# A change to a kernel

A Trainium2 kernel in raw Bass. Each change is traced through the code before it is run; then its result is given, and at the end why.

## The inputs

From the reference program:

~~~python
D_MODEL = 1024
BATCH = 1
SEQ = 512
DEPTH = 1
CHUNK = 64
N_MEM = 256
EPS = 1e-6
ROPE_THETA = 10000.0
NEG = -1e30
A_HEADS = 4
A_DK = 64
A_DV = 2 * A_DK
A_QK_W = A_HEADS * 2 * A_DK
A_WIDTH = A_HEADS * A_DV
Q_BLOCK = 128
B_HEADS = 8
B_DH = 64
B_WIDTH = B_HEADS * B_DH
B_LEFT_CHUNKS = 8
B_MAX_REL = 256
X_HEADS = 4
X_DH = D_MODEL // X_HEADS
D_FF = -(-(8 * D_MODEL) // (3 * 256)) * 256
OFF_QA = 0
OFF_KA = OFF_QA + A_QK_W
OFF_VA = OFF_KA + A_QK_W
OFF_QB = OFF_VA + A_WIDTH
OFF_KB = OFF_QB + B_WIDTH
OFF_VB = OFF_KB + B_WIDTH
OFF_GA = OFF_VB + B_WIDTH
OFF_GB = OFF_GA + D_MODEL
IN_COLS = OFF_GB + D_MODEL
GRID_W = 64
CTX_LEN = 256
D_HYENA = 512
D_GLA = D_MODEL - D_HYENA
GLA_HEADS = 4
GLA_DK = D_GLA // 2
GLA_DV = D_GLA
GLA_HEAD_DK = GLA_DK // GLA_HEADS
GLA_HEAD_DV = GLA_DV // GLA_HEADS
GATE_RANK = 16
GATE_NORMALIZER = 16.0
GLA_CHUNK = 64
SHORT_CONV = 3
FILTER_EMB = 33
FILTER_BANDS = (FILTER_EMB - 1) // 2
FILTER_HIDDEN = 64
FAST_DECAY_PCT = 0.3
def setup_inputs(seed=0):
    out = dict(first_inputs(seed))
    for name, value in second_inputs(seed + 1).items():
        if name != "x":
            out[name + "_2"] = value
    return out
def setup_inputs(seed=0):
    import zlib
    import numpy as np
    out = dict(_drawn_inputs(seed))
    spreads = {}
    factors = {'lam_k1': 3.595,
     'lam_q2': 3.807,
     'rel_bias': 8.0,
     'norm_cross_g': 8.0,
     'norm_mem_g': 6.595,
     'ctx_2': 3.68,
     'c_ctx_2': 4.791,
     'conv_b_2': 3.777,
     'gk_b_fwd_2': 8.0,
     'gk_w_bwd_2': 3.787,
     'gk_b_bwd_2': 8.0,
     'gla_norm_2': 8.0,
     'norm_ffn_g': 5.65,
     'norm_mlp_2': 3.799}
    for name, (base, spread) in spreads.items():
        noise = np.random.default_rng([zlib.crc32(name.encode()), seed]).standard_normal(out[name].shape)
        drawn = base * np.exp(spread * noise) if base else spread * noise
        out[name] = __import__('jax').numpy.asarray(drawn.astype(out[name].dtype))
    for name, factor in factors.items():
        out[name] = (out[name] * factor).astype(out[name].dtype)
    return out
~~~

## The kernel

This version passes the check below. Parts that the changes do not touch are left out, as marked.

~~~python
import collections
from contextlib import ExitStack
import concourse.bass as bass
import numpy as np
from concourse import mybir
ALU = mybir.AluOpType
ACT = mybir.ActivationFunctionType
AX = mybir.AxisListType
F32 = mybir.dt.float32
F32R = mybir.dt.float32r
P = 128
D = 1024
DT = D // P
S = 512
ST = S // P
MEM = 256
# ... lines 17 to 19 left out
NCH = S // CHUNK
A_HEADS, A_DK = 4, 64
B_HEADS, B_DH = 8, 64
X_HEADS = 4
D_FF = 2816
FT = D_FF // P
# ... lines 26 to 30 left out
HT = D_HY // P
# ... lines 32 to 49 left out
SLOTS = 3
ADA_SETS = 4
# ... lines 52 to 55 left out
SLAB_KT = 8
# ... lines 57 to 61 left out
VEC_AT, _at = {}, 0
for _name, _n in VEC_ROWS:
    VEC_AT[_name] = _at
    _at += _n
VECS = _at
VEC_SPLIT = VEC_AT["b_ada_2"]
class Stage:
    def __init__(self, name, n, kt, source, ring=(0, 1, 2), wide=False, gives=None):
        self.name, self.n, self.kt, self.source, self.ring = name, n, kt, source, ring
        self.wide = wide
        self.gives = gives or (lambda i: True)
class Unit:
    def __init__(self, stage, i, u):
        self.stage, self.i, self.u = stage, i, u
        self.slot, self.turn = u % SLOTS, u // SLOTS
        self.out = self.bank = self.free = None
class Own:
    def __init__(self, eng, sem):
        self.eng, self.sem, self.n = eng, sem, 0
    def mark(self, ins):
        ins.then_inc(self.sem, 1)
        self.n += 1
    def settle(self):
        self.eng.wait_ge(self.sem, self.n)
    def step(self, ins):
        self.mark(ins)
        self.settle()
def build(nc, t, out):
    ctx = ExitStack()
    with ctx:
# ... lines 92 to 99 left out
        def sem(name):
            return ctx.enter_context(nc.semaphore(name))
        raw = [place(f"raw{i}", [P, SLAB_KT, P]) for i in range(SLOTS)]
        WH = [place(f"WH{i}", [P, SLAB_KT, P], F32R) for i in range(SLOTS)]
        WL = [place(f"WL{i}", [P, SLAB_KT, P], F32R) for i in range(SLOTS)]
# ... lines 105 to 111 left out
        acc = place("acc", [P, S])
        tmp_at = top[0]
        tmp = [place(f"tmp{i}", [P, S]) for i in range(4)]
        ident = place("ident", [P, P])
        ones = place("ones", [P, P])
        vec = place("vec", [P, VECS])
        cS = place("cS", [P, DT, 2])
        mod = place("mod", [P, 48, 2])
        gain = place("gain", [P, 4, DT])
# ... lines 121 to 146 left out
        mod_rows = hz("mod_rows", 0, [16 * ADA_SETS, P])
# ... lines 148 to 177 left out
        fH = z("fH", 0, [P, FT, S], F32R)
        fL = z("fL", 44, [P, FT, S], F32R)
        ctxtok = z("ctxtok", 88, [P, 2, D])
        ctxT = z("ctxT", 96, [P, DT, MEM])
        ctx_sq = z("ctx_sq", 44, [P, D])
        rc = z("rc", 88, [P, MEM])
        acc2 = z("acc2", 89, [P, S])
        r2 = z("r2", 91, [P, S])
        abH = z("abH", 0, [P, 2, HT, S], F32R)
# ... lines 187 to 195 left out
        ab = [hz(f"ab{i}", 21 + 2 * i, [P, S]) for i in range(2)]
        hb = [hz(f"hb{i}", 25 + 2 * i, [P, S]) for i in range(2)]
        ab2 = [hz(f"ab2{i}", kb, [P, S]) for i, kb in enumerate((29, 19))]
        nsum = z("nsum", 91, [P, S])
        cH = z("cH", 0, [P, DT, MEM], F32R)
        cL = z("cL", 8, [P, DT, MEM], F32R)
# ... lines 202 to 217 left out
        last = z("last", 105, [P, 4, NCH])
# ... lines 219 to 242 left out
        ps = ctx.enter_context(nc.psum_tensor("ps", [P, 8, S], F32))
        def bank(i, n=S, m=P):
            return ps[0:m, i, 0:n]
# ... lines 246 to 248 left out
        def columns(w, k0=0, kt=DT, c0=0):
            v = w.rearrange("(k p) n -> p k n", p=P)[:, k0:k0 + kt, :]
            return lambda i: v[:, :, (i + c0) * P:(i + c0 + 1) * P]
# ... lines 252 to 261 left out
        gu = t["w_gate_up"][0].rearrange("(k p) n -> p k n", p=P)
# ... lines 263 to 267 left out
        stages = [
            Stage("ra", 4, DT, row_pairs(w_in, 0), (0, 1, 2, 5), True),
            Stage("rb", 4, DT, columns(w_in, c0=4), (6, 0, 1, 2)),
            Stage("va", 4, DT, row_pairs(w_in, 8 * P), (3, 4, 7, 5), True),
            Stage("vb", 4, DT, row_pairs(w_in, 20 * P), (0, 1, 2, 6), True),
            Stage("qkb", 8, DT, columns(w_in, c0=12), (0, 1)),
            Stage("gate", 16, DT, columns(w_in, c0=24), (0, 1)),
            Stage("up", 16, 4, pairs(up_a, up_b)),
            Stage("out", 8, DT, columns(t["w_out"][0]), (1, 2, 0)),
            Stage("mk", 8, DT, columns(w_ckv)),
            Stage("mv", 8, DT, row_pairs(w_ckv, 8 * P), (3, 4, 5, 6), True, lambda i: i % 4 >= 2),
            Stage("cq", 8, DT, columns(t["w_cq"][0]), (0, 1)),
# ... lines 280 to 286 stand in the diff
            Stage("ogp", 4, DT, columns(w_in2, c0=20), (0, 1)),
            Stage("grp", 1, DT, lambda i: gates_slab, (2,)),
            Stage("kp", 2, DT, columns(w_in2, c0=14), (2, 0)),
            Stage("vp", 4, DT, row_pairs(w_in2, 16 * P), (1, 4, 0, 3), True),
            Stage("hyp", 12, DT, columns(w_in2), (1, 0)),
            Stage("uu", 8, 4, columns(t["k_dft"], kt=4), (5, 6, 3, 4, 2, 7, 0, 1)),
            Stage("inv", 2, 8, lambda i: t["k_inv"][i], (5, 6)),
            Stage("wo", 8, DT, columns(t["w_out_2"][0])),
        ] + [Stage(f"m1_{q}", 8, DT, columns(w_m1, c0=8 * q)) for q in (0, 1)] + [
            Stage("m2_0", 8, DT, columns(w_m2, 0)),
            Stage("m1_2", 8, DT, columns(w_m1, c0=16)),
            Stage("m2_1", 8, DT, columns(w_m2, 8)),
            Stage("m1_3", 8, DT, columns(w_m1, c0=24)),
            Stage("m2_2", 8, DT, columns(w_m2, 16)),
            Stage("m2_3", 8, DT, columns(w_m2, 24)),
        ]
        st = {s_.name: s_ for s_ in stages}
        order = []
        for s_ in stages:
            if s_.name == "hyp":
# ... lines 307 to 313 stand in the diff
        outs, in_bank, made = 0, {}, collections.Counter()
        parts = [Stage("sa", HT, 2, None), Stage("sb", HT, 2, None, (1, 2, 0))]
        for un in U_:
            if not un.stage.gives(un.i):
                continue
            made_here = [un]
            if un.stage.name == "sp":
                made_here = [Unit(parts[un.i], i, un.u) for i in range(HT)]
            for one in made_here:
                at[one.stage.name, one.i] = one
                one.out, one.bank = outs, one.stage.ring[made[one.stage.name] % len(one.stage.ring)]
                made[one.stage.name] += 1
# ... lines 326 to 331 stand in the diff
            return at[name, 0].u
        def first_out(name):
            return at[name, 0].out
        width = lambda s_: 2 * RANK if s_.name == "grp" else P
# ... lines 336 to 339 left out
        slab_in = [sem(f"slab_in{i}") for i in range(SLOTS)]
        high_done = sem("high_done")
        low_done = sem("low_done")
        unit_done = sem("unit_done")
        bank_free = sem("bank_free")
        res = {n: sem("res_" + n) for n in
# ... lines 346 to 351 left out
        vec_t, x_t, x_sq, x_c, x_acc, stat_sum, stat_v, stat_r = (
            sem(n) for n in ("vec_t", "x_t", "x_sq", "x_c", "x_acc", "stat_sum",
                             "stat_v", "stat_r"))
        row_kept = sem("row_kept")
# ... lines 356 to 360 left out
        ada_done, mod_mm = sem("ada_done"), sem("mod_mm")
        ada_in = [sem(f"ada_in{i}") for i in range(4)]
        row_out, ada_v = sem("row_out"), sem("ada_v")
        scored, maxed, exped, normed, turned, kept, pv_done = (
            {k: sem(f"{n}_{k}") for k in ("ab", "c")} for n in
# ... lines 366 to 371 left out
        y_ok, silu_done, side_in, own_v, own_a, mod_ok = (
            sem(n) for n in ("y_ok", "silu_done", "side_in", "own_v", "own_a", "mod_ok"))
# ... lines 374 to 376 left out
        gate_in, gate_h, gate_ok = (sem("gate_" + n) for n in ("in", "high", "ok"))
# ... lines 378 to 382 left out
        res_sq = {n: sem("square_" + n) for n in ("out", "co", "dn2", "wo", "m2_3")}
        md_t, md_h, md_ok = (sem(n) for n in ("md_t", "md_h", "md_ok"))
        g_mm, g_y, g_ln, g_cum, g_ex, g_arg, g_qk, g_done = (
            sem("gla_" + n) for n in ("mm", "y", "ln", "cum", "ex", "arg", "qk", "done"))
# ... lines 387 to 390 left out
        ab_done, ab_sq, ab_h, ab_l, nsum_ok, filter_norm_ok = (
            sem(n) for n in ("ab_done", "ab_sq", "ab_h", "ab_l", "nsum_ok", "filter_norm_ok"))
# ... lines 393 to 398 left out
        STATS = ["x", "mem", "cross", "ffn", "ctx", "mix2_early", "mix2", "mlp2_early", "mlp2", "fin2_early", "fin2"]
        stat_no = {n: i for i, n in enumerate(STATS)}
# ... lines 401 to 438 left out
        FILL = [(at[name, i], p) for name, i in WEAVE for p in ((0, 1) if name == "hyp" else (None,))]
# ... lines 440 to 443 left out
        def ended_at(s_):
            un, part = FILL[s_ - 1] if 0 < s_ <= len(FILL) else (None, 0)
# ... lines 446 to 451 left out
        def fetch_ada(eng, h):
            at_col, k0 = ada_block(h) * S, h % 2 * (DT // 2)
# ... lines 454 to 459 left out
        def _(sp):
# ... lines 461 to 468 left out
            def load(lo, hi):
                for un in U_[lo:hi]:
                    if un.u >= SLOTS:
                        sp.wait_ge(low_done, un.u - (SLOTS - 1))
                    s_ = un.stage
                    dst = wide(raw[un.slot]) if s_.wide else raw[un.slot][:, 0:s_.kt, 0:width(s_)]
                    sp.dma_start(dst, s_.source(un.i)).then_inc(slab_in[un.slot], 16)
# ... lines 476 to 495 left out
            sp.wait_ge(unit_done, first_u("up"))
# ... lines 497 to 507 left out
            sp.wait_ge(md_ok, 2 * DT)
# ... lines 509 to 519 left out
        def _(pool):
            pool.memset(ones[:], 1.0).then_inc(const_in, 1)
            for un in U_:
                s_, n = un.stage, width(un.stage)
                pool.wait_ge(high_done, un.u + 1)
                if s_.name == "grp":
                    pool.tensor_tensor(quarters(WH[un.slot])[:, :, 3, :], raw[un.slot][:, :, 0:n],
                                       quarters(WH[un.slot].bitcast(F32))[:, :, 0, :], ALU.subtract).then_inc(low_done, 1)
                else:
# ... lines 529 to 535 stand in the diff
                if un is at["qp", 0]:
                    pool.memset(gate_raw[:], 0.0).then_inc(const_in, 1)
                for n, (name, i, one, two, less, both) in enumerate(UNFOLD):
                    if un is at[name, i]:
                        if n == 0:
                            pool.wait_ge(bank_free, at["sb", 3].out + 1)
                        pool.tensor_tensor(spec[:, less, :], spec[:, one, :], spec[:, two, :], ALU.subtract).then_inc(const_in, 1)
                        pool.wait_ge(const_in, CONSTS_IN + 2 * n + 1)
                        pool.tensor_tensor(spec[:, both, :], spec[:, one, :], spec[:, two, :], ALU.add).then_inc(const_in, 1)
# ... lines 545 to 552 left out
        def _(act):
            own = Own(act, own_a)
            def high(u):
                if u >= len(U_):
                    return
                un = U_[u]
                act.wait_ge(slab_in[un.slot], un.turn * 16 + 16)
                if u >= SLOTS:
                    act.wait_ge(unit_done, u - SLOTS + 1)
                s_, n = un.stage, width(un.stage)
                if s_.name == "grp":
                    act.activation(quarters(WH[un.slot])[:, :, 0:3, :], three(raw[un.slot]), ACT.Copy).then_inc(high_done, 1)
                    return
                act.activation(WH[un.slot][:, 0:s_.kt, 0:n], raw[un.slot][:, 0:s_.kt, 0:n],
                               ACT.Copy).then_inc(high_done, 1)
            def follow(name, after=None, lo=0):
                for i in range(lo, st[name].n):
                    high(at[name, i].u + SLOTS)
                    if after:
                        after(at[name, i])
            def prep_tile(n0, k, dst):
                act.wait_ge(x_t, n0 + k + 1)
                act.activation(dst, bank(3 + k % 2, MEM), ACT.Copy).then_inc(x_c, 1)
            def side_square(src, squares, c, n):
                act.activation(squares[:], src, ACT.Square, accum_out=tok_r[:, c:c + 1]).then_inc(x_sq, 1)
                act.wait_ge(x_sq, n)
            def side_root(name, c):
                act.wait_ge(stat_v, stat_no[name] + 1)
                act.activation(tok_r[:, c:c + 2], tok_r[:, c:c + 2], ACT.Sqrt).then_inc(tok_rr, 1)
            def side_keep(name, dst):
                act.wait_ge(stat_sum, stat_no[name] + 1)
                act.activation(dst[:], bank(6, MEM), ACT.Copy).then_inc(stat_r, 1)
            def root_table():
                own.step(act.activation(warm[:], ones[:, 0:1], ACT.Sqrt))
            def stat(name, dst, n=S):
                root_table()
                act.wait_ge(stat_v, stat_no[name] + 1)
                act.activation(dst[:, 0:n], tmp[3][:, 0:n], ACT.Sqrt).then_inc(stat_r, 1)
            def squared(un, g=None, second=None):
                name, i = un.stage.name, un.i
                act.wait_ge(bank_free, un.out + 1)
                if i >= 2:
                    act.wait_ge(res[name], i if g else i - 1)
                act.activation(tmp[i % 2][:], x[:, i, :], ACT.Square).then_inc(res_sq[name], 1)
                if second:
                    act.activation(tmp[2 + i % 2][:], x[:, i, :], ACT.Square, scale=vcol(second, i)).then_inc(res_sq[name], 1)
                if g:
                    act.activation(hH[:, i, :], x[:, i, :], ACT.Identity, scale=vcol(g, i)).then_inc(res_high[name], 1)
# ... lines 601 to 650 left out
            def exp_ab(g):
# ... lines 652 to 654 left out
                if kind == "a":
                    if n >= 4:
                        act.wait_ge(turned["ab"], g - 3)
                    for c in range(2):
                        ins = act.activation(pA[n % 4][:, c, 0:nk], bank(3 + 2 * (n % 2) + c, nk), ACT.Exp,
                                             bias=tiny[:, k + c:k + c + 1], scale=A_DK ** -0.5,
                                             accum_out=tiny[:, 8 + k + c:9 + k + c])
                else:
                    ins = act.activation(pB[n % 4][:, 0:nk], pB[n % 4][:, 0:nk], ACT.Exp,
                                         bias=tiny[:, k:k + 1], scale=1.0, accum_out=tiny[:, 8 + k:9 + k])
# ... lines 665 to 676 left out
            for g in range(STEPS):
                if g < AB:
                    exp_ab(g)
                un, part = half_at(g)
# ... lines 681 to 758 left out
            def keep_c(m):
# ... lines 760 to 763 left out
                act.activation(pcH[h % 2][:, :, qt * P:(qt + 1) * P],
                               bank(7, MEM).rearrange("p (t c) -> p t c", c=P), ACT.Copy).then_inc(turn_high, 1)
# ... lines 766 to 773 left out
            act.wait_ge(stat_r, stat_no["cross"] + 1)
# ... lines 775 to 794 left out
            def keep_rows(m):
                if m:
                    act.wait_ge(row_out, 16 * m)
                act.wait_ge(ada_done, m + 1)
                act.activation(rows[:], bank(5), ACT.Copy).then_inc(row_kept, 1)
                act.wait_ge(row_kept, m + 1)
                act.dma_start(mod_dram[4 * m:4 * m + 4, :], rows[0:97:32, :]).then_inc(row_out, 16)
            for i in range(2 * FT):
# ... lines 803 to 807 left out
                else:
                    act.wait_ge(prod_ok, i // 2 + 1)
                    act.activation(fH[:, i // 2, :], bank(un.bank), ACT.Copy).then_inc(f_high, 1)
# ... lines 811 to 813 left out
                if i == 3:
                    side_keep("ctx", rc)
                if i - 1 in ADA_SUMS_AT:
                    keep_rows(ADA_SUMS_AT.index(i - 1))
                if i == 34:
                    act.dma_start(zT[:], t["k_z"]).then_inc(filt_in, 16)
                    act.dma_start(fw[0:EMB, 0, :], t["filt_w1_2"][0]).then_inc(filt_in, 16)
                    act.dma_start(fw[:, 1, :], t["filt_w2_2"][0]).then_inc(filt_in, 16)
                    act.dma_start(fw[:, 2, :], t["filt_w3_2"][0]).then_inc(filt_in, 16)
# ... lines 823 to 830 stand in the diff
                    act.wait_ge(f_arg, i // 2)
                    act.activation(fh[(i // 2 - 1) % 2][:], ft[0][:], ACT.Sin).then_inc(f_sin, 1)
                if i == 2:
                    for e in range(2):
                        act.dma_start(fout[HID * e:HID * e + HID, :], t["filt_wout_2"][0][:, e * D_HY:(e + 1) * D_HY]).then_inc(filt_in, 16)
# ... lines 836 to 860 stand in the diff
                else:
                    high(un.u + SLOTS)
                act.activation(dst, bank(un.bank), ACT.Copy).then_inc(bank_free, 1)
            shift_1 = lambda k: mod[:, k, 0:1]
            root_table()
            act.wait_ge(bank_free, at["dn2", 7].out + 1)
            for i in range(3):
                keep_spec(at["sa", i], spec[:, i, :])
            act.wait_ge(stat_v, stat_no["mix2"] + 1)
            act.activation(tok_r[:, 0:8], tok_r[:, 0:8], ACT.Sqrt).then_inc(tok_rr, 1)
            keep_spec(at["sa", 3], spec[:, 3, :])
            for i, some in enumerate(((0, 1), (2,), (3,), (4, 5, 6, 7))):
# ... lines 873 to 878 left out
            def soft(g):
# ... lines 880 to 883 left out
                act.activation(a[:], a[:], ACT.Ln, bias=ones[:, 0:1]).then_inc(g_ln, 1)
# ... lines 885 to 900 left out
            def keep_kend(g):
                act.wait_ge(kend_mm, g + 1)
                act.activation(kendT[g][:], bank(7).rearrange("p (t c) -> p t c", c=P), ACT.Copy)
                act.activation(kendcT[g][:], bank(2, MEM).rearrange("p (t c) -> p t c", c=P), ACT.Copy).then_inc(kend_kept, 1)
            def conv_middle(un):
# ... lines 906 to 912 left out
                act.activation(dst, bank(un.bank), ACT.Identity, scale=vcol("conv_w_2", 12 + tile),
                               bias=vcol("conv_b_2", tile)).then_inc(conv_t, 1)
            def keep_o(j):
                act.wait_ge(o_mm, 2 * j + 2)
                for h in (2 * j, 2 * j + 1):
                    act.activation(o2[h % 2][:], bank(O_BANK[h]), ACT.Square).then_inc(o_sq, 1)
# ... lines 919 to 991 left out
            def hidden_high(q):
                def one(un):
# ... lines 994 to 1015 left out
        def _(pe):
# ... lines 1017 to 1027 left out
            def token_sums(src, c0, b=7):
                for tt in range(ST):
                    ins = pe.matmul(ps[:, b, c0 + tt:c0 + tt + 1], src[:, tt * P:(tt + 1) * P], ones[:, 0:1],
                                    start=True, stop=True, skip_group_check=True)
                return ins
# ... lines 1033 to 1036 left out
            def unit(un, rh, rl, n=S, m=P, extra=None):
                pe.wait_ge(high_done, un.u + 1)
                if un.free:
                    pe.wait_ge(bank_free, un.free)
                for dst, rh_, rl_, n_ in [(bank(un.bank, n, m), rh, rl, n)] + ([extra(un)] if extra else []):
                    k, kt = 0, un.stage.kt
                    for w, a in ((WH, rh_), (WH, rl_), (WL, rh_)):
                        if w is WL:
                            pe.wait_ge(low_done, un.u + 1)
                        for q in range(kt):
                            ins = pe.matmul(dst, w[un.slot][:, q, 0:m], a[:, q, :], start=(k == 0), stop=(k == 3 * kt - 1))
                            k += 1
                ins.then_inc(unit_done, 1)
# ... lines 1050 to 1167 left out
            def values(name, parts, lo=0):
                for c in range(4):
                    un = at[name, lo + c]
                    wh, wl = wide(WH[un.slot]), wide(WL[un.slot])
                    if c == 0 and name != "vp":
                        free = max(at[name, lo + i].free or 0 for i in range(4))
# ... lines 1174 to 1269 left out
            for g in range(STEPS):
# ... lines 1271 to 1280 left out
                un, part = half_at(g)
# ... lines 1282 to 1408 left out
            def filter_out(tt):
                if tt == 0:
                    pe.wait_ge(filt_in, 16 * 15)
                pe.wait_ge(f_sin, 3)
                if tt >= 2:
                    pe.wait_ge(ab_done, tt - 1)
                for o in range(2):
                    for j in range(2):
                        rows = slice(HID * j, HID * j + HID)
                        ins = pe.matmul(ps[64 * o:64 * o + 64, (3, 6)[tt % 2] + j, :],
                                        fh[0][rows, tt * P + 64 * o:tt * P + 64 * o + 64], fout[rows, :],
                                        start=True, stop=True, skip_group_check=True)
                ins.then_inc(f_out, 1)
            pe.wait_ge(small_ok, SILU_OK)
            for i in range(2 * FT):
                if i == 0:
                    opening("gu", hH, hL, tiles(), res["co"], 1)
                    stat("co")
                else:
                    unit(at["gu", i], hH, hL)
                if i == 2:
                    pe.wait_ge(tok_rr, 2)
# ... lines 1431 to 1462 stand in the diff
                if un.free:
                    pe.wait_ge(bank_free, un.free)
                for w, a in ((WH, abH), (WH, abL), (WL, abH)):
                    if w is WL:
                        pe.wait_ge(low_done, un.u + 1)
                    for q in range(2):
                        ins = pe.matmul(bank(un.bank), w[un.slot][:, 2 * i + q, :], a[:, c, 2 * (i // 2) + q, :],
                                        start=(k == 0), stop=(k == 5))
                        k += 1
                ins.then_inc(spec_done if i < HT - 1 else unit_done, 1)
            for i in range(2):
                spectrum("sa", i)
            pe.wait_ge(res_sq["dn2"], 2 * DT)
            token_sums(tmp[1], 0, 4)
            token_sums(tmp[3], 4, 4).then_inc(stat_sum, 1)
# ... lines 1478 to 1485 left out
            for c in range(6):
                pe.wait_ge(md_ok, c + 1)
                for un in qp:
                    if c == 0:
                        pe.wait_ge(high_done, un.u + 1)
                        pe.wait_ge(bank_free, un.free)
                    pe.matmul(bank(un.bank), WH[un.slot][:, c, :], hH[:, c, :], start=(c == 0), stop=False)
                    pe.matmul(bank(un.bank), WH[un.slot][:, c, :], hL[:, c, :], start=False, stop=False)
            for un in qp:
                pe.wait_ge(low_done, un.u + 1)
                for q in range(6):
                    pe.matmul(bank(un.bank), WL[un.slot][:, q, :], hH[:, q, :], start=False, stop=False)
            for c in (6, 7):
                pe.wait_ge(md_ok, c + 1)
# ... lines 1500 to 1502 left out
            pe.wait_ge(md_ok, 2 * DT)
            def with_context(un):
                unit(un, hH, hL, S, P, lambda un: (bank(3 + un.bank, MEM), cH, cL, MEM))
            def gate_mm(g):
                if g:
                    pe.wait_ge(g_y, g)
                else:
                    pe.wait_ge(bank_free, at["grp", 0].out + 1)
# ... lines 1511 to 1513 left out
            def ranks(un):
                pe.wait_ge(low_done, un.u + 1)
                pe.wait_ge(bank_free, un.free)
# ... lines 1517 to 1737 left out
        def _(dve):
# ... lines 1739 to 1750 left out
            def rest(src, dh, dl):
                return dve.tensor_tensor(dl, src, dh.bitcast(F32), ALU.subtract)
# ... lines 1753 to 1799 left out
            def times_r(dst, rr=r, n=S):
                def one(un):
# ... lines 1802 to 1822 left out
            def evict_ab(g):
                un, part = half_at(g)
# ... lines 1825 to 1841 left out
                    dve.tensor_scalar(tiny[:, k:k + 2], tiny[:, k:k + 2], -(A_DK ** -0.5), None, ALU.mult).then_inc(maxed["ab"], 1)
# ... lines 1843 to 1849 left out
                    dve.tensor_scalar(tiny[:, k:k + 1], tiny[:, k:k + 1], -1.0, None, ALU.mult).then_inc(maxed["ab"], 1)
# ... lines 1851 to 1858 left out
                    dve.scalar_tensor_tensor(p1, p1, tiny[:, 8 + k:9 + k], p2, ALU.mult, ALU.add).then_inc(normed["ab"], 1)
# ... lines 1860 to 1862 left out
                    dve.tensor_scalar(p, p, tiny[:, 8 + k:9 + k], None, ALU.mult).then_inc(normed["ab"], 1)
# ... lines 1864 to 1920 left out
            for k in range(DT):
                for j in range(2):
                    un = at["up", 2 * k + j]
                    dve.wait_ge(unit_done, un.u + 1)
# ... lines 1925 to 1935 left out
                rest(both, mgH[:, k, :], mgL[:, k, :]).then_inc(res["up"], 1)
                dve.wait_ge(res["up"], k + 1)
            memory_tile(DT - 1)
            def residual(name, scale=None, g=None, squares=True, done=None, second=None, after=None, ahead=None, hi=None):
                if squares:
                    own.step(dve.memset(acc[:], 0.0))
                def one(un):
                    xm = x[:, un.i, :]
                    dve.wait_ge(unit_done, un.u + 1)
                    if scale is None:
                        dve.tensor_tensor(xm, bank(un.bank), xm, ALU.add).then_inc(bank_free, 1)
                    else:
                        dve.scalar_tensor_tensor(xm, bank(un.bank), scale(un.i), xm, ALU.mult, ALU.add).then_inc(bank_free, 1)
                    taken(un)
                    if ahead:
                        ahead(un.i)
                    if not squares:
                        if after:
                            after(un.i)
                        return
                    if un.i == DT - 1 and not g:
                        if after:
                            after(un.i)
                        return
                    if g:
                        dve.wait_ge(res_high[done], un.i + 1)
                        low(xm, vcol(g, un.i), hH[:, un.i, :], hL[:, un.i, :]).then_inc(res[done], 1)
                        if un.i < DT - 1:
                            dve.wait_ge(res_sq[done], un.i + 1)
                            own.settle()
                            own.mark(dve.tensor_tensor(acc[:], acc[:], tmp[un.i % 2][:], ALU.add))
                        return
                    dve.wait_ge(res_sq[done], (2 if second else 1) * (un.i + 1))
                    if second:
                        own.mark(dve.tensor_tensor(acc2[:], acc2[:], tmp[2 + un.i % 2][:], ALU.add))
                    dve.tensor_tensor(acc[:], acc[:], tmp[un.i % 2][:], ALU.add).then_inc(res[done], 1)
# ... lines 1972 to 1977 stand in the diff
            def key_tile(un):
                b = bank(un.bank, MEM)
                dve.wait_ge(unit_done, un.u + 1)
                dve.tensor_tensor(b, b, rm[:], ALU.mult).then_inc(key_ok, 1)
                dve.wait_ge(cross_high, KEY_HIGH + un.i + 1)
                rest(b, kcH[:, un.i, :], kcL[:, un.i, :]).then_inc(bank_free, 1)
                taken(un)
            def query_tile(un):
                dve.wait_ge(cross_high, QUERY_HIGH + un.i + 1)
                rest(bank(un.bank), qcH[:, un.i % 4, :], qcL[:, un.i % 4, :]).then_inc(bank_free, 1)
# ... lines 1988 to 1993 left out
            dve.wait_ge(stat_sum, stat_no["cross"] + 1)
# ... lines 1995 to 1998 left out
            dve.wait_ge(stat_r, stat_no["cross"] + 1)
# ... lines 2000 to 2014 left out
            def out_c(h):
                dve.wait_ge(pv_done["c"], h + 1)
                dve.wait_ge(o_high, h + 1)
                for j, b_ in enumerate((2, 6)):
                    c = 2 * h + j
                    rest(bank(b_), oH[:, c, :], oL[:, c, :]).then_inc(pv_out, 1)
# ... lines 2021 to 2042 left out
            dve.wait_ge(stat_r, stat_no["ffn"] + 1)
# ... lines 2044 to 2066 left out
            for p in range(FT):
                gate_un, up_un = at["gu", 2 * p], at["gu", 2 * p + 1]
                dve.wait_ge(unit_done, gate_un.u + 1)
                dve.tensor_tensor(tmp[p % 3][:], bank(gate_un.bank), r[:], ALU.mult).then_inc(bank_free, 1)
                ada_ops(9 * p - 6, 9 * p - 1)
                dve.wait_ge(unit_done, up_un.u + 1)
                dve.wait_ge(silu_done, 2 * p + 2)
                dve.tensor_tensor(bank(up_un.bank), bank(up_un.bank), tmp[p % 3][:], ALU.mult).then_inc(prod_ok, 1)
                ada_ops(9 * p - 1, 9 * p)
                dve.wait_ge(f_high, p + 1)
                rest(bank(up_un.bank), fH[:, p, :], fL[:, p, :]).then_inc(bank_free, 1)
                taken(up_un)
# ... lines 2079 to 2084 stand in the diff
                i = un_i // 2
                dve.wait_ge(f_mm, i + 1)
                if i:
                    dve.wait_ge(f_sin, i)
                own.step(dve.tensor_scalar(ft[0][:], bank(6), fvec[:, i:i + 1], fvec[:, 3:4], ALU.add, ALU.mult))
                own.step(dve.tensor_scalar(ft[1][:], ft[0][:], 1.0 / (2 * np.pi), ROUND, ALU.mult, ALU.add))
                own.step(dve.tensor_scalar(ft[1][:], ft[1][:], -ROUND, None, ALU.add))
                own.step(dve.scalar_tensor_tensor(ft[0][:], ft[1][:], -TWO_PI_HI, ft[0][:], ALU.mult, ALU.add))
                own.step(dve.scalar_tensor_tensor(ft[0][:], ft[1][:], -TWO_PI_LO, ft[0][:], ALU.mult, ALU.add))
                dve.tensor_scalar(ft[0][:], ft[0][:], PI_SAFE, -PI_SAFE, ALU.min, ALU.max).then_inc(f_arg, 1)
            def filter_rows(un_i):
                tt = un_i // 2
                if un_i % 2 == 0:
                    dve.wait_ge(filt_in, 16 * 15)
                    dve.wait_ge(f_out, tt + 1)
                    for j in range(2):
                        own.mark(dve.tensor_tensor(hb[j][:], bank((3, 6)[tt % 2] + j), decay[:, tt, :], ALU.mult))
                    own.settle()
                    if tt == 0:
                        own.step(dve.memset(hb[1][0:1, :], 0.0))
                    dve.tensor_tensor(ab[0][:], hb[0][:], hb[1][:], ALU.add)
                    dve.tensor_tensor(ab[1][:], hb[0][:], hb[1][:], ALU.subtract).then_inc(ab_done, 1)
                    dve.wait_ge(ab_done, tt + 1)
                    return
                dve.wait_ge(ab_h, tt + 1)
                for j in range(2):
                    ins = rest(ab[j][:], abH[:, j, tt, :], abL[:, j, tt, :])
                ins.then_inc(ab_l, 1)
                dve.wait_ge(ab_l, tt + 1)
                dve.wait_ge(ab_sq, tt + 1)
# ... lines 2115 to 2139 stand in the diff
                    own.step(dve.tensor_scalar(nrm[:], ps[:, 5, 0:HT], 0.5, EPS, ALU.mult, ALU.add))
                    dve.reciprocal(nrm[:], nrm[:]).then_inc(filter_norm_ok, 1)
            def beside_norms(un_i):
# ... lines 2143 to 2152 stand in the diff
            dve.wait_ge(stat_sum, stat_no["mix2"] + 1)
            own.mark(dve.scalar_tensor_tensor(tok_r[:, 0:4], ps[:, 4, 0:4], 1.0 / D, tok_r[:, 0:4], ALU.mult, ALU.add))
            own.step(dve.scalar_tensor_tensor(tok_r[:, 4:8], ps[:, 4, 4:8], 1.0 / D, tok_r[:, 4:8], ALU.mult, ALU.add))
            own.step(dve.reciprocal(tok_r[:, 0:4], tok_r[:, 0:4]))
            own.step(dve.tensor_tensor(tok_r[:, 4:8], tok_r[:, 4:8], tok_r[:, 0:4], ALU.mult))
# ... lines 2158 to 2161 left out
            def modulate(n0, which, shift):
                for k in range(DT + 1):
                    if k < DT:
                        if n0 + k >= 3:
                            dve.wait_ge(md_ok, n0 + k - 2)
                        if n0 == 0 and k in (3, 4):
                            dve.wait_ge(bank_free, at["sb", k - 2].out + 1)
                        dve.scalar_tensor_tensor(scaled(n0, k, S), x[:, k, :], gain[:, which, k:k + 1], bank(6),
                                                 ALU.mult, ALU.mult).then_inc(md_t, 1)
                    if k >= 1:
                        q = k - 1
                        dve.wait_ge(md_h, n0 + k)
                        dve.scalar_tensor_tensor(hL[:, q, :], scaled(n0, q, S), shift(q), hH[:, q, :].bitcast(F32),
                                                 ALU.add, ALU.subtract).then_inc(md_ok, 1)
                dve.wait_ge(md_ok, n0 + DT)
# ... lines 2177 to 2184 stand in the diff
                un = at[name, i]
                dve.wait_ge(unit_done, un.u + 1)
                ins = dve.tensor_scalar(dst, bank(un.bank, S, m), scale, None, ALU.mult)
                if also is not None:
                    ins = dve.tensor_scalar(also, bank(3 + un.bank, MEM, m), scale, None, ALU.mult)
# ... lines 2190 to 2197 left out
            dve.tensor_tensor(gate_w[low_rows, :, :], gate_raw[low_rows, :, :], gate_w[low_rows, :, :].bitcast(F32),
                              ALU.subtract).then_inc(gate_ok, 1)
            grp, gr_low = at["grp", 0], slice(32, 64)
            dve.wait_ge(unit_done, grp.u + 1)
# ... lines 2202 to 2204 left out
            rest(ps[gr_low, 3 + grp.bank, 0:MEM], gr[gr_low, S:S + MEM], gr[gr_low, S:S + MEM]).then_inc(bank_free, 1)
            dve.wait_ge(gate_in, GLA_IN)
            def gate_in_(g):
                dve.wait_ge(g_mm, g + 1)
                bias = vcol("gk_b_fwd_2" if g < 2 else "gk_b_bwd_2", g % 2)
                if g >= 2:
                    dve.wait_ge(g_cum, g - 1)
                dve.tensor_scalar(lg[g % 2][:], ps[:, 6:8, :].rearrange("p a b -> p (a b)")[:, 0:S + MEM],
                                  bias, None, ALU.add).then_inc(g_y, 1)
            def sums(g):
# ... lines 2215 to 2225 left out
                else:
                    dve.tensor_tensor(a[:, S:S + MEM], a[:, S:S + MEM], b[:, S:S + MEM], ALU.subtract).then_inc(g_cum, 1)
            def to_edge(g):
                edge = CHUNK - 1 if g < 2 else 0
                ac = cum[g][:, 0:S].rearrange("p (n c) -> p n c", c=CHUNK)
                dve.tensor_tensor(arg[g % 2][:].rearrange("p (n c) -> p n c", c=CHUNK),
                                  ac[:, :, edge:edge + 1].to_broadcast([P, NCH, CHUNK]), ac, ALU.subtract).then_inc(g_arg, 1)
# ... lines 2233 to 2419 left out
                own.mark(dve.scalar_tensor_tensor(x[:, k, :], x[:, k, :], vcol("norm_final_g", k), bank(7), ALU.mult, ALU.mult))
# ... lines 2421 to 2446 left out
            for name, q in (("m1_0", 0), ("m1_1", 1), ("m2_0", 0), ("m1_2", 2), ("m2_1", 1), ("m1_3", 3),
# ... lines 2448 to 2450 left out
                else:
                    residual(name, lambda i: mod[:, 40 + i, 0:1], squares=(q == 3),
                             done="m2_3" if q == 3 else None, hi=DT - 1 if q == 3 else None,
                             after=(lambda i: keep_final(i - 1) if i else None) if q == 3 else None)
# ... lines 2455 to 2486 left out
    tt = np.arange(S)
# ... lines 2488 to 2524 left out
def kernel(**inputs):
# ... lines 2526 to 2538 left out
    for i, (shape, dtype) in enumerate(_OUTS):
        dt = _mybir.dt.from_np(_np.dtype(dtype))
        outs.append(nc.dram_tensor(f"out_{i}_dram", shape, dt, kind="ExternalOutput").ap())
# ... lines 2542 to 2545 left out
~~~

## The check

Each version is built for the chip and then run in the instruction-level simulator with its race detector on. The run must end, and the outputs must be finite and agree with the reference within bounds. A version can fail by a data race, a semaphore race, a deadlock, NaN or inf, wrong values, a read of memory that it has not written, or a refusal by the build. The simulator fills memory that was never written with NaN and refuses most reads of bytes that still belong to an earlier tile.

## Change 1, to the kernel above

~~~diff
--- before.py
+++ after.py
@@ -280,7 +280,7 @@
             Stage("co", 8, DT, columns(t["w_co"][0]), (0, 1, 5)),
             Stage("gu", 44, DT, pairs(gu[:, :, 0:D_FF], gu[:, :, D_FF:2 * D_FF])),
             Stage("dn0", 8, 8, columns(t["w_down"][0], 0, 8)),
-            Stage("dn1", 8, 7, columns(t["w_down"][0], 8, 7)),
+            Stage("dn1", 8, 7, columns(t["w_down"][0], 8, 7), gives=lambda i: False),
             Stage("dn2", 8, 7, columns(t["w_down"][0], 15, 7)),
             Stage("sp", 2, DT, lambda i: t["k_spec"][i]),
             Stage("qp", 2, DT, columns(w_in2, c0=12), (3, 4)),
@@ -307,7 +307,9 @@
                 order += [(st[name], i) for name, i in WEAVE]
             elif s_.name == "ogp":
                 order += [(s_, 0), (s_, 1), (st["grp"], 0), (s_, 2), (s_, 3)]
-            elif s_.name not in ("uu", "grp"):
+            elif s_.name == "dn1":
+                order += [(st[name], i) for i in range(s_.n) for name in ("dn1", "dn2")]
+            elif s_.name not in ("uu", "grp", "dn2"):
                 order += [(s_, i) for i in range(s_.n)]
         U_ = [Unit(s_, i, u) for u, (s_, i) in enumerate(order)]
         at = {(un.stage.name, un.i): un for un in U_}
@@ -326,6 +328,8 @@
                 one.free = in_bank.get(one.bank, 0)
                 outs += 1
                 in_bank[one.bank] = outs
+        SUMS_AT = 22
+        down = [at["dn0", j] if j < DT else at[f"dn{1 + j % 2}", (j - DT) // 2] for j in range(3 * DT)]
         rope_units = [at[name, i] for name in ("ra", "rb") for i in range(4)]
         OPEN_BANK, SWAP_BANK = (3, 4, 6, 7), (3, 7, 3, 7, 3, 7, 3, 6)
         def first_u(name):
@@ -529,7 +533,7 @@
                     pool.tensor_tensor(WL[un.slot][:, 0:s_.kt, 0:n], raw[un.slot][:, 0:s_.kt, 0:n],
                                        WH[un.slot][:, 0:s_.kt, 0:n].bitcast(F32),
                                        ALU.subtract).then_inc(low_done, 1)
-                if s_.name in ("gu", "dn0") and 3 <= un.u - first_u("gu") <= 2 * FT + 1 and (un.u - first_u("gu")) % 2:
+                if s_.name in ("gu", "dn0", "dn1") and 3 <= un.u - first_u("gu") <= 2 * FT + 1 and (un.u - first_u("gu")) % 2:
                     p = (un.u - first_u("gu") - 3) // 2
                     pool.wait_ge(silu_done, 2 * p + 1)
                     pool.tensor_tensor(tmp[p % 3][:], tmp[p % 3][:], r[:], ALU.mult).then_inc(silu_done, 1)
@@ -823,8 +827,20 @@
                     for k, name in enumerate(("filt_b1_2", "filt_b2_2", "filt_b3_2", "filt_freq_2")):
                         for e in range(2):
                             act.dma_start(fvec[HID * e:HID * e + HID, k:k + 1], t[name].rearrange("a p -> p a")).then_inc(filt_in, 16)
-            for i in range(8):
-                high(at["dn0", i].u + SLOTS)
+            def high_ab(tt):
+                act.wait_ge(ab_done, tt + 1)
+                for j in range(2):
+                    ins = act.activation(abH[:, j, tt, :], ab[j][:], ACT.Copy)
+                ins.then_inc(ab_h, 1)
+                for j in range(2):
+                    ins = act.activation(ab2[j][:], ab[j][:], ACT.Square)
+                ins.then_inc(ab_sq, 1)
+            for i, un in enumerate(down):
+                high(un.u + SLOTS)
+                if un.stage.name == "dn2":
+                    squared(un, second="norm_final_g")
+                if i in (9, 11, 13, 15):
+                    high_ab((i - 8) // 2)
                 if i == 3:
                     act.dma_start(decay[:], t["k_decay"].rearrange("(t p) c -> p t c", p=P)).then_inc(filt_in, 16)
                 if i in (2, 4, 6):
@@ -836,25 +852,13 @@
                 if i == 4:
                     act.wait_ge(row_out, 16 * ADA_SETS)
                     act.dma_start(mod_rows[:], mod_dram[:, :].rearrange("b (m p) -> (b m) p", p=P)).then_inc(row_out, 16)
-            def high_ab(un):
-                if un.i % 2:
-                    tt = un.i // 2
-                    act.wait_ge(ab_done, tt + 1)
-                    for j in range(2):
-                        ins = act.activation(abH[:, j, tt, :], ab[j][:], ACT.Copy)
-                    ins.then_inc(ab_h, 1)
-                    for j in range(2):
-                        ins = act.activation(ab2[j][:], ab[j][:], ACT.Square)
-                    ins.then_inc(ab_sq, 1)
-            follow("dn1", high_ab)
-            follow("dn2", lambda un: squared(un, second="norm_final_g"))
             def modulate(n0, shift, dh, tiles=range(DT)):
                 for k in tiles:
                     act.wait_ge(md_t, DT + n0 // 2 + k + 1)
                     act.activation(dh[:, k, :], scaled(n0, k, S), ACT.Identity, bias=shift(k)).then_inc(md_h, 1)
             def context_high(tiles):
                 for k in tiles:
-                    act.activation(cH[:, k, :], ctxT[:, k, :], ACT.Identity, bias=mod[:, k, 1:2]).then_inc(md_h, 1)
+                    act.activation(cH[:, k, :], ctxT[:, k, :], ACT.Copy).then_inc(md_h, 1)
             def keep_spec(un, dst):
                 if un.i < HT - 1:
                     act.wait_ge(spec_done, (HT - 1) * "ab".index(un.stage.name[1]) + un.i + 1)
@@ -1431,32 +1435,48 @@
                     spread(6, 10, 2).then_inc(stat_sum, 1)
                 if i in ADA_SUMS_AT:
                     ada(ADA_SUMS_AT.index(i))
+            def part_down(un):
+                last, into = un.stage.name == "dn2", at["dn2", un.i]
+                k0, kt = 15 if last else 8, un.stage.kt
+                pe.wait_ge(high_done, un.u + 1)
+                if into.free and not last:
+                    pe.wait_ge(bank_free, into.free)
+                for e, (w, a) in enumerate(((WH, fH), (WH, fL), (WL, fH))):
+                    if w is WL:
+                        pe.wait_ge(low_done, un.u + 1)
+                    for q in range(kt):
+                        ins = pe.matmul(bank(into.bank), w[un.slot][:, q, :], a[:, k0 + q, :], start=(not last and e == 0 and q == 0),
+                                        stop=(last and e == 2 and q == kt - 1))
+                ins.then_inc(unit_done, 1)
             pe.wait_ge(bank_free, at["gu", 29].out + 1)
-            for i in range(8):
-                unit(at["dn0", i], fH[:, 0:8], fL[:, 0:8])
+            for i, un in enumerate(down):
+                if i == DT:
+                    pe.wait_ge(bank_free, at["gu", 43].out + 1)
+                if i < DT:
+                    unit(un, fH[:, 0:8], fL[:, 0:8])
+                else:
+                    part_down(un)
                 if i in (1, 3, 5):
                     filter_mm(i // 2)
-            filter_out(0)
-            for i in range(8):
-                unit(at["dn1", i], fH[:, 8:15], fL[:, 8:15])
-                if i in (1, 3, 5):
-                    filter_out(i // 2 + 1)
-            pe.wait_ge(row_out, 16 * (ADA_SETS + 1))
-            pe.transpose(ps[:, 5, 0:64], mod_rows[:], ident[0:64, 0:64]).then_inc(mod_mm, 1)
-            pe.wait_ge(bank_free, at["gu", 43].out + 1)
-            for i in range(8):
-                unit(at["dn2", i], fH[:, 15:22], fL[:, 15:22])
-                if i == 1:
+                if i == 7:
+                    filter_out(0)
+                if i in (9, 11, 13):
+                    filter_out((i - 8) // 2 + 1)
+                if i == 15:
+                    pe.wait_ge(row_out, 16 * (ADA_SETS + 1))
+                    pe.transpose(ps[:, 5, 0:64], mod_rows[:], ident[0:64, 0:64]).then_inc(mod_mm, 1)
+                if i == 17:
                     pe.wait_ge(mod_ok, 1)
                     pe.wait_ge(nsum_ok, HT)
                     for c in range(HT):
                         ins = pe.matmul(ps[:, 5, c:c + 1], nsum[:, c * P:(c + 1) * P], ones[:, 0:1], start=True,
                                         stop=True, skip_group_check=True)
                     ins.then_inc(filter_norm_ok, 1)
+                if i == SUMS_AT:
+                    pe.wait_ge(res["dn2"], DT - 1)
+                    token_sums(acc, 0)
+                    token_sums(acc2, 4).then_inc(stat_sum, 1)
             pe.wait_ge(ab_l, HT)
-            pe.wait_ge(res["dn2"], DT - 1)
-            token_sums(acc, 0)
-            token_sums(acc2, 4).then_inc(stat_sum, 1)
             def spectrum(name, i):
                 c, un, k = "ab".index(name[1]), at[name, i], 0
                 pe.wait_ge(high_done, un.u + 1)
@@ -1972,6 +1992,8 @@
                     dve.wait_ge(res[done], un.i + 1)
                     if after:
                         after(un.i)
+                if name[0:2] == "dn":
+                    return one
                 each(name, one, 0, hi)
             residual("out", g="norm_cross_g", done="out")
             dve.wait_ge(stat_r, stat_no["mem"] + 1)
@@ -2079,6 +2101,9 @@
                 if p == 1:
                     dve.wait_ge(stat_r, stat_no["ctx"] + 1)
                 ada_ops(9 * p, 9 * p + 3)
+                if p >= FT - DT:
+                    k = p - (FT - DT)
+                    own.mark(dve.tensor_tensor(ctxT[:, k, :], ctxT[:, k, :], rc[:], ALU.mult))
             def filter_layer(un_i):
                 if un_i not in (1, 3, 5):
                     return
@@ -2115,25 +2140,22 @@
                 own.step(dve.tensor_tensor(nsum[:], nsum[:], ab2[0][:], ALU.add))
                 dve.tensor_tensor(nsum[:], nsum[:], ab2[1][:], ALU.add).then_inc(nsum_ok, 1)
                 dve.wait_ge(nsum_ok, tt + 1)
-            residual("dn0", squares=False, after=filter_layer)
-            own.step(dve.memset(nsum[:], 0.0))
-            residual("dn1", squares=False, after=filter_rows)
-            dve.wait_ge(mod_mm, 1)
-            b_ada = vec[:, VEC_AT["b_ada_2"]:VEC_AT["b_ada_2"] + 48]
-            made = ps[:, 5, 0:16 * ADA_SETS].rearrange("p (s j) -> p s j", j=16)
-            for c in range(2):
-                dve.tensor_tensor(mod[:, 0:16, c].rearrange("p (s j) -> p s j", j=4), made[:, :, 8 + 4 * c:12 + 4 * c],
-                                  b_ada[:, 0:16].rearrange("p (s j) -> p s j", j=4), ALU.add)
-            dve.tensor_tensor(mod[:, 16:48, 0].rearrange("p (s j) -> p s j", j=8), made[:, :, 0:8],
-                              b_ada[:, 16:48].rearrange("p (s j) -> p s j", j=8), ALU.add).then_inc(mod_ok, 1)
-            dve.wait_ge(mod_ok, 1)
-            for c, (name, m, col) in enumerate((("norm_mix_2", 8, 0), ("norm_mix_2", 8, 1), ("norm_mlp_2", 32, 0))):
-                own.mark(dve.scalar_tensor_tensor(gain[:, c, :], mod[:, m:m + DT, col], 1.0,
-                                                  vec[:, VEC_AT[name]:VEC_AT[name] + DT], ALU.add, ALU.mult))
-            own.settle()
-            c = VEC_AT["norm_final_g"]
-            own.step(dve.tensor_tensor(gain[:, 3, :], gain[:, 0, :], vec[:, c:c + DT], ALU.mult))
-            own.step(dve.memset(acc2[:], 0.0))
+            def modulation():
+                dve.wait_ge(mod_mm, 1)
+                b_ada = vec[:, VEC_AT["b_ada_2"]:VEC_AT["b_ada_2"] + 48]
+                made = ps[:, 5, 0:16 * ADA_SETS].rearrange("p (s j) -> p s j", j=16)
+                for c in range(2):
+                    dve.tensor_tensor(mod[:, 0:16, c].rearrange("p (s j) -> p s j", j=4), made[:, :, 8 + 4 * c:12 + 4 * c],
+                                      b_ada[:, 0:16].rearrange("p (s j) -> p s j", j=4), ALU.add)
+                dve.tensor_tensor(mod[:, 16:48, 0].rearrange("p (s j) -> p s j", j=8), made[:, :, 0:8],
+                                  b_ada[:, 16:48].rearrange("p (s j) -> p s j", j=8), ALU.add).then_inc(mod_ok, 1)
+                dve.wait_ge(mod_ok, 1)
+                for c, (name, m, col) in enumerate((("norm_mix_2", 8, 0), ("norm_mix_2", 8, 1), ("norm_mlp_2", 32, 0))):
+                    own.mark(dve.scalar_tensor_tensor(gain[:, c, :], mod[:, m:m + DT, col], 1.0,
+                                                      vec[:, VEC_AT[name]:VEC_AT[name] + DT], ALU.add, ALU.mult))
+                own.settle()
+                c = VEC_AT["norm_final_g"]
+                own.step(dve.tensor_tensor(gain[:, 3, :], gain[:, 0, :], vec[:, c:c + DT], ALU.mult))
             def filter_norm(un_i):
                 if un_i == 3:
                     dve.wait_ge(filter_norm_ok, NRM_SUMMED)
@@ -2143,10 +2165,27 @@
                 filter_norm(un_i)
                 if un_i < 4:
                     for k in (2 * un_i, 2 * un_i + 1):
-                        dve.scalar_tensor_tensor(ctxT[:, k, :], ctxT[:, k, :], gain[:, 1, k:k + 1], rc[:],
-                                                 ALU.mult, ALU.mult).then_inc(md_t, 1)
-            dve.wait_ge(stat_r, stat_no["ctx"] + 1)
-            residual("dn2", done="dn2", second="norm_final_g", after=beside_norms)
+                        dve.tensor_scalar(ctxT[:, k, :], ctxT[:, k, :], gain[:, 1, k:k + 1], mod[:, k, 1:2],
+                                          ALU.mult, ALU.add).then_inc(md_t, 1)
+            dve.wait_ge(row_out, 16 * ADA_SETS)
+            own.step(dve.memset(acc2[:], 0.0))
+            add_tile = residual("dn0", squares=False)
+            down_tile = residual("dn2", done="dn2", second="norm_final_g")
+            for i, un in enumerate(down):
+                if i < DT:
+                    add_tile(un)
+                if un.stage.name == "dn2":
+                    down_tile(un)
+                if i < 8:
+                    filter_layer(i)
+                elif i < 16:
+                    if i == 8:
+                        own.step(dve.memset(nsum[:], 0.0))
+                    filter_rows(i - 8)
+                else:
+                    beside_norms(i - 16)
+                if i == 15:
+                    modulation()
             dve.wait_ge(stat_sum, stat_no["mix2_early"] + 1)
             own.mark(dve.tensor_scalar(tok_r[:, 0:4], ps[:, 7, 0:4], 1.0 / D, EPS, ALU.mult, ALU.add))
             own.step(dve.tensor_scalar(tok_r[:, 4:8], ps[:, 7, 4:8], 1.0 / D, None, ALU.mult))
@@ -2177,8 +2216,7 @@
             def context_low():
                 for k in range(DT):
                     dve.wait_ge(md_h, DT + k + 1)
-                    dve.scalar_tensor_tensor(cL[:, k, :], ctxT[:, k, :], mod[:, k, 1:2], cH[:, k, :].bitcast(F32),
-                                             ALU.add, ALU.subtract).then_inc(md_ok, 1)
+                    rest(ctxT[:, k, :], cH[:, k, :], cL[:, k, :]).then_inc(md_ok, 1)
                 dve.wait_ge(md_ok, 2 * DT)
             modulate(0, 3, lambda k: mod[:, k, 0:1])
             def copy_unit(name, i, dst, scale=1.0, also=None, m=P):
~~~

### Trace

1. The hunks in order.
 - `dn1` gets `gives=lambda i: False`, so it has no bank or output number.
 - `order` interleaves `dn1`, `dn2`.
 - `down` lists 24 units, and `SUMS_AT = 22`.
 - Pool's silu condition names `dn1`.
 - ACT runs one loop over `down`, with `high_ab(tt)` at 9, 11, 13, 15 and `squared` on each `dn2`. `cH` becomes a plain Copy.
 - PE gains `part_down`, one accumulation over two units, with the filter, transpose, norm and early token sums placed by index.
 - `residual` returns `one` for "dn" names.
 - DVE multiplies `ctxT` by `rc` in the gate loop. `modulation()` is wrapped, and `acc` and `acc2` are cleared before `dn0`.
 - `beside_norms` uses `tensor_scalar` with gain and shift, and `context_low` uses `rest`.

2. Index map. For j=8, `down` gives `dn{1+0}`, 0; j=9 gives `dn2`, 0; j=22 gives `dn1`, 7; j=23 gives `dn2`, 7. `order` pushes the same sequence, and `dn2` is excluded from the general branch, so no unit appears twice. Unit numbers are contiguous and the total is unchanged.

3. Banks. `dn0` takes 0,1,2,0,1,2,0,1. `dn2` takes the same eight. `dn2`,0 is freed by `dn0`,6, `dn2`,1 by `dn0`,7, `dn2`,2 by `dn0`,5 and `dn2`,3 by `dn2`,0. Does anything printed use an output number of `dn1`? The waits name `gu`, `dn2`, `sb` and `grp`; `part_down` uses `into.free` from `dn2`. `squared` and `residual` see only `dn2` and `dn0`. The printed lines leave no `None` in arithmetic.

4. PSUM accumulation. `dn1`,i starts with `start=True` only at e=0, q=0 and never stops; `dn2`,i never starts and stops at e=2, q=6. The Trainium skill's PSUM page says a start clears written bits over its own bank. Does anything start in that bank between the two? Extra matmuls at 9, 11, 13, 15 and 17 come after a `dn2` unit. Those at 22 fall between `dn1`,7 and `dn2`,7, but go to bank 7, while the open group is in bank 1. The partial sum survives. Tiles 8..14 and 15..21 cover the rest of FT=22.

5. Availability of `fH`. At i=8, PE waits `bank_free` for `gu`,43, whose `rest` is the last writer of `fH`/`fL` tile 21. `dn0` reads tiles 0..7 behind the wait on `gu`,29. Both reads are covered.

6. Weight slots. `part_down` waits `high_done` and, before WL, `low_done`; its last matmul increments `unit_done`. ACT's `high(un.u + SLOTS)` waits `unit_done >= un.u+1`, as before. For unit 21 the target is `sp`,0; for 23 it is `qp`,0. One release per unit still holds. Pool's odd distances 3..45 reach only `dn0`,1, so the added name changes nothing.

7. Deadlock walk, first trips. PE i=7 runs `filter_out(0)` after `f_sin` 3, which ACT gives at i=6 after `f_arg` 3, which DVE gives at index 5 after `filter_mm(2)` at PE i=5. DVE i=8 clears `nsum` and reaches `ab_done` 1. PE i=9 finishes `dn2`,0. DVE adds it and increments `bank_free`; ACT squares twice (`res_sq` 2) and then runs `high_ab(0)`. DVE takes `res_sq` first and then `filter_rows(1)` waits `ab_h` 1. The order matches ACT's.

8. Middle. PE i=11 `filter_out(2)` waits `ab_done` 1, PE i=13 waits 2, and DVE i=10 needs `f_out` 2 from PE i=9. ACT i=11 needs `ab_done` 2 from DVE i=10. At i=15 PE transposes after `row_out` 80, and DVE runs `filter_rows(7)` then `modulation()`. PE i=17 needs `mod_ok` 1 and `nsum_ok` 4, both given by DVE at 15. DVE's `filter_norm` at i=19 needs that product. No cycle appears.

9. Early sums at i=22. PE waits `res["dn2"] >= 7`, so tiles 0..6 are added. DVE reaches this after `dn2`,6 at i=21, which needs `res_sq` 14 and no later PE unit. Could `dn2`,7 write `acc` under the read? `if un.i == DT - 1 and not g` returns first. The `acc2` add is issued before the `acc` add that carries `res`, on a strict FIFO engine. Bank 7 was last read by DVE for tt=3, at i=14. This is ordered.

10. `tmp` is now squared into from i=9, while the filter still runs. `tmp[i%2]` for i>=2 waits `res` i-1; for 0 and 1, `bank_free` of `dn2` puts it after the gate loop on DVE. Does a filter buffer share bytes with `tmp`? `tmp_at` is used only in left-out lines, and the placement of `decay`, `ft`, `fh`, `fout` is left out too. Printed `ab`, `hb`, `ab2` lie at `hz` 19..31. No printed overlap exists.

11. Bytes of `abH`: 2*4*512*4 = 16 KiB at z 0, exactly `fH` tiles 0..7. These are dead after `dn0`,7, whose matmuls precede `filter_out(0)` and so `ab_done` 1. `dn1` and `dn2` read from 16 KiB up. `abL` is placed in left-out lines; it was already written while tiles 8..14 were read. Could it lie on tiles 15..21? `dn2` read those after the `abL` writes in the passing order, so that is excluded too.

12. `acc2` at z 89..91 is cleared earlier, behind `row_out >= 64`. ACT issues the fifth DMA only after itself seeing 64, so that wait means the four row DMAs. `rc` is 88..89, `nsum` 91..93 and `fL` ends at 88. `ctxtok` (88..96) must be dead once `rc` is written. Whether `zT` or `fw` lies at 89 is in left-out lines. `acc` is separately placed, and its printed readers have finished by then.

13. `ctxT` times `rc`. The removed `stat_r` wait for "ctx" is matched by the one at p==1, before p=14..21. Tiles k=0..7 are each multiplied once with `own.mark`; the `own.step` on `acc2` settles them. Later `ctxT*gain[1]+mod[:,k,1:2]` has two fp32 pointer scalars, legal on VectorE. `modulation` settled `gain`, and `mod` is covered by `mod_ok` 1. `cH` Copy and `cL = ctxT - cH` keep the shift exactly once. `md_t` still gets 8 increments before `modulate(0, …)`.

14. The `dn2` closure chain: each `acc2` add follows the previous tile's `wait_ge(res[done])`, so read-after-write stays ordered. `acc` is cleared by a step inside `residual("dn2")` before any tile.

15. Weighing. No printed fault was found. The riskiest new accesses are the early `acc2` clear, guarded by `row_out >= 64`, and the squares into `tmp` during the filter, closed by `bank_free` and `res`; a left-out alias is the remaining doubt. The forecast is a pass.

Verdict before the run: it passes the check (chance of passing: 83 in 100).

### Result

The version passed the check. It also gave the right result on a Trainium2 chip.

## Why change 1 passed

A near version failed with a data race:

~~~text
RaceCondition: Single-core race (core 0)
WRITE(acc2_150) without proper synchronization with prior op READ(rows_93) that updates row_out to 64, but this WRITE only waited on row_out >= 48. The prior op is SDMA packets on HWDGE queue of Activation (qActDynamicHW) engines 0,1,2,3 (#43 on engine 0).
Prior Instruction I-2723 : ACT DMACopy wait:S[row_kept]>=4 out=[dt.float32@mod_sums_dram_set+6144:[[512, 4], [1, 512]]] in=[dt.float32@rows_93_set:[[16384, 4], [1, 512]]] queue=qActDynamicHW mode=Copy oob_is_err=True cce_op=AluOpType.bypass single_packet=False ant_dge_precooked=False  update:S[row_out]+=16
[cut]
~~~

From that version to this one (the hunks that bear on the fault; 5 others are left out):

~~~diff
--- before.py
+++ after.py
@@ -2165,7 +2168,11 @@
                         dve.tensor_scalar(ctxT[:, k, :], ctxT[:, k, :], gain[:, 1, k:k + 1], mod[:, k, 1:2],
                                           ALU.mult, ALU.add).then_inc(md_t, 1)
+            dve.wait_ge(row_out, 16 * ADA_SETS)
             own.step(dve.memset(acc2[:], 0.0))
+            add_tile = residual("dn0", squares=False)
             down_tile = residual("dn2", done="dn2", second="norm_final_g")
             for i, un in enumerate(down):
+                if i < DT:
+                    add_tile(un)
                 if un.stage.name == "dn2":
                     down_tile(un)
~~~

The most breakable place is the moved `own.step(dve.memset(acc2[:], 0.0))`. The message shows that `acc2` overlaps `rows`, which each `keep_rows` DMA reads on its way to `mod_dram`.

In the kernel before the change the clear stood behind `dve.wait_ge(mod_mm, 1)`, and PE did that transpose only after `row_out` reached 80. The change moves the clear ahead of the whole `down` loop and loses that cover.

The near version has the clear there with nothing in front. Its run reports the write against the fourth row DMA, the read that takes `row_out` to 64, while only 48 was covered. The 48 is likely inherited from `act.wait_ge(row_out, 16 * m)` with m = 3, which precedes the fourth copy into `rows`.

This version adds `dve.wait_ge(row_out, 16 * ADA_SETS)`, that is 64. The four row DMAs give exactly 64, and the fifth DMA on the semaphore is issued only after ACT itself has waited for 64, so its increments cannot fill the count. The Trainium skill's DMA page says only the full increment means the transfer is complete. The wait cannot block for ever: all four DMAs are issued in ACT's gate loop, before `down`.

The trace in hindsight. The forecast was right. Step 12 decided it: the early clear stands "behind `row_out >= 64`", and the fifth DMA cannot supply part of that count. It did not name `rows` as the tile sharing those bytes; the near version's message does. Steps 10, 11 and 12 leaned on left-out placements (`decay`, `ft`, `fh`, `fout`, `abL`, `zT`, `fw`); the pass shows that no race was reported there in the simulator, and the chip result was right.

To carry over. When a clear of an overlaid tile is moved earlier, list the waits it used to stand behind and check that the new place still waits for the full count of every DMA that reads the old tile, with no later DMA able to fill that count.
